# A change to a kernel

A Trainium2 kernel in Tile. Each change is traced through the code before it is run; then its result is given, and at the end why.

## The inputs

From the reference program:

~~~python
D_MODEL = 1024
BATCH = 1
SEQ = 256
DEPTH = 2
HEAD_DIM = 64
FOX_HEADS = 8
FOX_WIDTH = FOX_HEADS * HEAD_DIM
DIFF_HEADS = 4
DIFF_QK_WIDTH = DIFF_HEADS * 2 * HEAD_DIM
DIFF_V_DIM = 2 * HEAD_DIM
DIFF_V_WIDTH = DIFF_HEADS * DIFF_V_DIM
IN_SPLIT_SIZES = (FOX_WIDTH, FOX_WIDTH, FOX_WIDTH, FOX_HEADS, DIFF_QK_WIDTH, DIFF_QK_WIDTH, DIFF_V_WIDTH, D_MODEL, D_MODEL)
IN_SPLIT_POINTS = tuple(int(p) for p in np.cumsum(IN_SPLIT_SIZES)[:-1])
N_IN = int(sum(IN_SPLIT_SIZES))
FOX_V_OFFSET = 2 * FOX_WIDTH
DIFF_V_OFFSET = 3 * FOX_WIDTH + FOX_HEADS + 2 * DIFF_QK_WIDTH
BLOCK_Q = 128
REL_BUCKETS = 32
REL_MAX_DISTANCE = 128
FGATE_BIAS_INIT = 3.0
D_FF = 2816
N_EXPERTS = 8
TOP_K = 2
D_FF_EXPERT = 3584
LN_EPS = 1e-5
SUBLN_EPS = 1e-5
DEEPNORM_ALPHA = (2.0 * DEPTH) ** 0.25
DEEPNORM_BETA = (8.0 * DEPTH) ** -0.25
N_DENSE = (DEPTH + 1) // 2
N_MOE = DEPTH // 2
kernel_name = 'hybrid_fox_diffattn_deepnorm_moe'
~~~

The reference program's inputs, by name, type and shape:

~~~text
x: float32 [1, 256, 1024]
ln_in_g: float32 [1024]
ln_in_b: float32 [1024]
w_in: float32 [2, 1024, 5128]
b_fgate: float32 [2, 8]
lam_q1: float32 [2, 64]
lam_k1: float32 [2, 64]
lam_q2: float32 [2, 64]
lam_k2: float32 [2, 64]
subln_g: float32 [2, 128]
w_branch_fox: float32 [2, 512, 1024]
w_branch_diff: float32 [2, 512, 1024]
w_out: float32 [2, 1024, 1024]
ln_mix_g: float32 [2, 1024]
ln_mix_b: float32 [2, 1024]
rel_bias: float32 [32, 4]
w_ffn_gate_up: float32 [1, 1024, 5632]
w_ffn_down: float32 [1, 2816, 1024]
w_router: float32 [1, 1024, 8]
w_expert_gate_up: float32 [1, 8, 1024, 7168]
w_expert_down: float32 [1, 8, 3584, 1024]
ln_ffn_g: float32 [2, 1024]
ln_ffn_b: float32 [2, 1024]
~~~

## The kernel

This version passes the check below. Parts that the changes do not touch are left out, as marked.

~~~python
import math
from contextlib import ExitStack
import numpy as np
import concourse.bass as bass
from concourse import mybir
F32 = mybir.dt.float32
F32R = mybir.dt.float32r
BF = mybir.dt.bfloat16
I32 = mybir.dt.int32
AF = mybir.ActivationFunctionType
OP = mybir.AluOpType
AX = mybir.AxisListType.X
D = 1024
S = 256
DEPTH = 2
KT = D // 128
FOX = 512
D_FF = 2816
FK = D_FF // 128
NE = 8
FE = 3584
ALPHA = (2.0 * DEPTH) ** 0.25
EPS = 1e-5
BIG = -1e30
C_FQ, C_FK, C_FV, C_FG = 0, 512, 1024, 1536
C_DQ, C_DK, C_DV, C_GA, C_GB = 1544, 2056, 2568, 3080, 4104
PW = 2048
FIXED = 7
# ... lines 29 to 36 stand in the diff
    dist = 255 - j
    n = np.maximum(dist, 0)
    large = 16 + (np.log(np.maximum(n, 1) / 16.0) / math.log(8.0) * 16.0).astype(np.int64)
    bucket = np.where(n < 16, n, np.minimum(large, 31))
    band = np.zeros((36, 384), np.float32)
    band[bucket, j] = (dist >= 0).astype(np.float32)
    band[32:36] = np.where(dist >= 0, 0.0, BIG).astype(np.float32)
    rows = np.zeros((128, 30), np.float32)
    rows[0:8, 0] = 1.0
    rows[8:16, 1] = 1.0
    rows[16:32, 2] = -1.0
    rows[16:24, 3] = 1.0
    rows[24:32, 4] = 1.0
    rows[0:16, 5] = 1.0
    for r in range(32):
        rows[r, 6 + (r % 2) * 4 + (r % 8) // 2] = 1.0
    rows[:, 14:22] = [7, 6, 5, 4, 3, 2, 1, 0]
    rows[:, 14 + FIXED] = -16.0 * S
    rows[:, 22:30] = SLOTS
    return band, rows
class Slot:
    def __init__(self, raw, size, load):
        self.raw, self.size, self.part = raw, size, {"h": [], "l": []}
        self.load = load
# ... lines 61 to 64 left out
class Packed:
    half = [slice(0, 64), slice(64, 128)]
    def __init__(self, body, name, place, slots, room, gates, acc, banks, rides=False):
        self.b, self.nc, self.rides = body, body.nc, rides
        self.name, self.place, self.slots, self.room = name, place, slots, room
        self.gates, self.acc = gates, acc
        self.bank, self.out_bank = banks
        self.parts = 128 // slots
        self.gate, self.hid = {}, {}
    def times(self, outs, x, w, first, last):
        return [(out, x, w.at("r", a, n), first, last) for out, a, n in outs]
    def go(self, products, loads):
        if self.rides:
            self.b.beside.append((products, loads))
        else:
            self.b.together(products, loads)
# ... lines 81 to 84 left out
    def up(self, p, ks, ws):
# ... lines 86 to 89 left out
        products = []
        for k, w in zip(ks, ws):
            for bk, (base, n) in zip(self.up_banks, cuts):
                outs = [(bk[self.slots * q:self.slots * (q + 1), :n], base + q * n, n) for q in range(self.parts)]
                products += self.times(outs, self.b.got[self.name][0](k), w, k == 0, k == KT - 1)
        self.go(products, [w.load for w in ws])
# ... lines 96 to 98 left out
    def up_end(self, p, bks, cuts):
        pool, _, _, gtag, gbufs = self.room
        for i, (bk, (base, n)) in enumerate(zip(bks, cuts)):
            if p % 2 == 0:
                self.gate[i] = pool.tile([128, 512], F32, name="gsilu", tag=gtag, bufs=gbufs)[:, :n]
                self.nc.scalar.activation(self.gate[i], bk[:, :n], AF.Silu)
            else:
                r = self.b.row_tile("rows")[:, :n]
                self.nc.vector.tensor_mul(r, bk[:, :n], self.gate[i])
                row = 512 * (WIDE[p][0] - 7) + base
                self.turn(r, slice(0, 128), n, [(row + q * n, q) for q in range(self.parts)])
    def turn(self, r, rows, n, places):
        tag, bufs = self.room[1:3]
        s = n // 128
        def f():
            tb = self.b.tp_bank()
# ... lines 115 to 124 left out
    def up_pair(self, c, k0, w):
        if k0 == 0:
            self.up_bank = self.bank()
        products = []
        for k in range(2):
            outs = [(self.up_bank[self.half[h ^ (c >= 6)]], 1024 * k + 512 * h, 512) for h in range(2)]
            products += self.times(outs, self.b.got[self.name][0](k0 + k), w, k0 + k == 0, k0 + k == KT - 1)
        self.go(products, [w.load])
        if k0 + 2 == KT:
            x = self.up_bank
            self.b.settling.append(lambda: self.pair_end(c, x))
    def pair_end(self, c, b):
        nc, half, (pool, _, _, gtag, gbufs) = self.nc, self.half, self.room
        if c < 8:
            s = pool.tile([128, 512], F32, name="gsilu", tag=gtag, bufs=gbufs)
            if c < 6:
                self.gate[c] = self.gate[c + 1] = s
                nc.scalar.activation(s, b, AF.Silu)
            else:
                self.gate[6] = s
                nc.scalar.activation(s[half[0]], b[half[1]], AF.Silu)
        if c >= 6:
            chunks = [(0, 0)] if c == 6 else [(c - 7, 1), (c - 6, 0)]
            r = self.b.row_tile("rows")
            for i, h in chunks:
                nc.vector.tensor_mul(r[half[h]], b[half[h]], self.gate[i][half[h]])
            self.turn(r, half[0] if c == 6 else slice(0, 128), 512, [(512 * i, h) for i, h in chunks])
    def downs(self):
        if self.parts == 2:
            groups = [(512 * i, 4) for i in range(4)] + [(3072, 2), (3328, 2), (2048, 4), (2560, 4)]
            return [[(r, s, j), (r, s, j + 1)] for r, s in groups for j in range(0, s, 2)]
        out = [[(512 * i, 4, j), (512 * i, 4, j + 1)] for i in range(4) for j in (0, 2)]
        for r in (2048, 2816):
            out += [[(r, 3, 0), (r, 3, 1)], [(r, 3, 2), (r + 384, 3, 2)], [(r + 384, 3, 0), (r + 384, 3, 1)]]
        return out
    def down(self, keys, w, first, last):
        if first:
            self.dn = self.bank()
        products = []
        if self.parts == 2:
            for i, (r, _, j) in enumerate(keys):
                outs = [(self.dn[self.half[h]], 1024 * i + 512 * h, 512) for h in range(2)]
                products += self.times(outs, self.hid[r, j], w, first and i == 0, last and i == 1)
        else:
            for h in range(2):
                for i, (r, _, j) in enumerate(keys):
# ... lines 171 to 209 stand in the diff
        self.b.split(*y, self.dn)
        def f():
            back = [[self.b.got[self.name][1][half[h], t * 128:(t + 1) * 128] for t in range(2)] for h in range(2)]
            for t in range(2):
                bks = [self.out_bank() for _ in half]
                self.b.in_turn([(bk, back[h][t], y[i][half[h]], i == 0, i == 1) for i in range(2) for h, bk in enumerate(bks)])
                for h, bk in enumerate(bks):
                    cs = slice(h * 512, h * 512 + 512)
                    nc.vector.scalar_tensor_tensor(self.acc[t][:, cs], bk, self.gates[t][:, self.place:self.place + 1], self.acc[t][:, cs],
                                                   op0=OP.mult, op1=OP.add)
        self.b.later_on(f)
class Body:
    def __init__(self, ctx, tc, a):
        self.tc, self.nc, self.a = tc, tc.nc, a
        self.const = ctx.enter_context(tc.tile_pool(name="const", bufs=1))
        self.keep = ctx.enter_context(tc.tile_pool(name="keep", bufs=2))
        self.dram = ctx.enter_context(tc.tile_pool(name="scr", bufs=1, space=bass.MemoryType.DRAM))
    def bank(self, tag, bufs):
        return self.ps.tile([128, 512], F32, name=tag, tag=tag, bufs=bufs)
    def side(self, ctx, name):
        return ctx.enter_context(self.tc.tile_pool(name=name, bufs=1, side="right", reuse_waits="tile"))
# ... lines 231 to 233 left out
    def mm_bank(self):
        return self.bank("mm", self.nb["mm"])
    def tp_bank(self):
        return self.bank("tp", self.nb["tp"])
    def aux_bank(self):
        return self.bank("aux", self.nb["aux"])
    def o_bank(self):
        return self.bank("o", self.nb["o"])
    def mm(self, out, lhsT, rhs, start, stop):
        self.made = self.nc.tensor.matmul(out, lhsT, rhs, start=start, stop=stop)
    def keep_busy(self, n, bank, behind=None):
        with ExitStack() as ctx:
            if behind:
                ctx.enter_context(self.tc.issue_after(behind.ins))
            for _ in range(n):
                self.mm(bank, self.onesb, self.onesb[:, None, :].to_broadcast([128, 4, 128]), True, True)
    def gran(self, name, dt=F32):
        return self.gp.tile([128, 1024], dt, name=name, tag="g", bufs=self.ng)
    def hgran(self, name, dt=F32):
        return self.wk.tile([128, 1024], dt, name=name, tag="hT", bufs=2)
    def hrow(self, name, dt=F32):
        return self.keep.tile([128, D], dt, name=name, tag="h", bufs=4)
    def weights_in(self, ctx, name, slots, size, parts, part):
        def pool(x):
            return ctx.enter_context(self.tc.tile_pool(name=name + x, bufs=1, reuse_waits="tile"))
        self.raws, self.parts = (slots, size), (parts, parts, part)
        self.one_raw, self.loads = None, 0
# ... lines 261 to 265 left out
    def raw(self):
        n, size = self.raws
# ... lines 268 to 273 left out
    def load(self, src):
        A, B = src.shape[1], src.shape[2]
        n, size = A * B, min(A * B, self.raws[1])
# ... lines 277 to 285 left out
    def piece(self, src, behind=None):
        A, B = src.shape[1], src.shape[2]
        raws = self.load(src)
        each = A * B // 2
        out, made = [], []
        for i in range(A * B // each):
            made.append([x.tile([128, self.parts[2]], F32R, name=p, tag=p, bufs=n) for p, n, x in zip(("whi", "wlo"), self.parts, (self.hi, self.pp))])
# ... lines 293 to 307 left out
    def slot(self, src, split=False):
        m, n = src.shape[1:]
        raw = self.raw()
        self.loaded = self.nc.sync.dma_start(raw[:, :m * n].rearrange("p (a b) -> p a b", b=n), src)
        w = Slot(raw, m * n, self.loaded)
        if split:
            for a in range(0, w.size, 1024):
                n = min(1024, w.size - a)
                both = [pool.tile([128, 1024], F32R, name="w" + p, tag="w" + p, bufs=4) for p, pool in (("hi", self.pp), ("lo", self.wp))]
                for p, x in zip("hl", both):
                    w.part[p].append(x)
                self.parted = self.split(both[0][:, :n], both[1][:, :n], raw[:, a:a + n])
        return w
# ... lines 321 to 334 left out
    def feat_wide(self, out, xT, k0, w, c0):
        both = xT[2]
# ... lines 337 to 340 left out
    def summed(self, out, bank, scale=1.0):
        x = self.wk.tile([128, 512], F32, name="sums", tag="sums", bufs=2)
        self.nc.scalar.activation(x, bank, AF.Copy, scale=scale)
# ... lines 344 to 361 left out
    def stream(self, name):
        both = [self.wk.tile([128, 4, 2, 256], F32R, name=f"{name}{half}", tag="hT", bufs=2) for half in range(2)]
# ... lines 364 to 376 left out
    def put_T_first(self, parts, src, tt):
# ... lines 378 to 382 left out
        first = self.nc.scalar.activation(cut[0], b3, AF.Copy)
# ... lines 384 to 389 left out
        for _ in range(3):
# ... lines 391 to 408 left out
    def ln_tile(self):
        return self.keep.tile([128, 2, 6], F32, name="ln_st", bufs=4)
    def ln_stats(self, r, st, hf):
        self.nc.vector.bn_stats(out=st[:, hf], in_=r[:, hf * 512:(hf + 1) * 512])
# ... lines 413 to 419 left out
        for _ in range(3):
# ... lines 421 to 431 left out
    def ln_apply(self, r, scale, gb, then):
        nc = self.nc
        mv, rstd = scale
        for hf in range(2):
            cs = slice(hf * 512, hf * 512 + 512)
# ... lines 437 to 449 left out
        gb = self.spread()
        self.keep_busy(3, idle, self.made)
        def pattern(name, shape, dt, base_val, cmp, fill, base, step, mult, tag=None, home=None):
# ... lines 453 to 455 left out
                x = (home or c).tile(shape, dt, name=name, **({"bufs": 1} if home else {}))
# ... lines 457 to 460 left out
        self.ident = pattern("ident", [128, 128], F32, 0.0, OP.not_equal, 1.0, 0, -1, 1)
# ... lines 462 to 493 left out
        self.rows = c.tile([128, 30], F32, name="rows")
# ... lines 495 to 498 left out
        gb = []
# ... lines 500 to 512 left out
        far = self.wk.tile([128, 512], F32, name="far", tag="p", bufs=2)
# ... lines 514 to 523 left out
        hi = self.at.tile([128, 4, 256], F32R, name="bias_h", bufs=1)
        lo = self.at.tile([128, 4, 256], F32R, name="bias_l", bufs=1)
# ... lines 526 to 747 left out
        gate = {}
        for nm, c0 in (("a", C_GA), ("b", C_GB)):
# ... lines 750 to 761 left out
        beside(fox(), (z for part in (proj("dk", C_DK, 1.0), proj("dq", C_DQ, 0.125), values()) for z in part), 0)
        beside(diff(), (z for i in range(4) for z in gating(i)), 0)
# ... lines 764 to 794 left out
        both = self.wk.tile([128, 512], F32, name="wrb", tag="p", bufs=2)[:, :128].rearrange("p (k i e) -> p k i e", i=2, e=8)
# ... lines 796 to 807 left out
    def out_norm(self, h, xT, w, nk, g, b, routed=False):
        gb = self.gb_load(g, b, (self.wk, "gb", 4))
        first = nk % 4
# ... lines 811 to 813 left out
        st = [self.ln_tile() for _ in range(2)]
# ... lines 815 to 818 left out
        def go(i, hf, t, part=None):
            k0, n = cuts[i]
            a, z = (0, n) if part is None else (part * n // 2, (part + 1) * n // 2)
            if i + a == 0:
                ps[t, hf] = self.aux_bank() if hf else self.mm_bank()
            last = k0 + z == nk
            self.tok(ps[t, hf], xT, k0 + a, pcs[i, hf][a:z], t, 0, 512, i + a == 0, last)
            if last:
                cs = slice(hf * 512, hf * 512 + 512)
                with self.tc.high_priority():
                    self.nc.vector.scalar_tensor_tensor(r[t][:, cs], h[t][:, cs], ALPHA, ps[t, hf], op0=OP.mult, op1=OP.add)
                    self.ln_stats(r[t], st[t], hf)
# ... lines 831 to 889 left out
        with self.tc.high_priority():
            self.hold = norm(0, self.ln_scale(st[0]))
            scale = self.ln_scale(st[1])
        self.first, self.late = None, self.hold
        norm(1, scale)
        return r, out[1]
    def ffn(self, xT):
# ... lines 897 to 899 left out
        for i in range(11):
# ... lines 901 to 906 left out
            if i == 0:
                pcs = [self.piece(w[:, :, c0:c0 + 256], self.hold if c0 else None) for c0 in (0, D_FF)]
                for t in range(2):
# ... lines 910 to 912 left out
                    s = self.wk.tile([128, 512], F32, name="silu", tag="p", bufs=2)
                    nc.scalar.activation(s[:, :256], b[:, :256], AF.Silu)
                    nc.vector.tensor_mul(s[:, :256], s[:, :256], b[:, 256:])
                    tb = self.tp_bank()
# ... lines 917 to 921 left out
            s, u = (self.wk.tile([128, 512], F32, name=x, tag=y, bufs=2) for x, y in (("silu", "p"), ("up", "p2")))
# ... lines 923 to 931 left out
            cs = slice((i % 2) * 512, (i % 2) * 512 + 512)
# ... lines 933 to 939 left out
    def route(self, lg):
        nc = self.nc
        V = nc.vector
        def small(name, shape, dt=F32):
# ... lines 944 to 968 left out
        place = small("place", [128, 8])
        V.tensor_reduce(place, cmp, axis=AX, op=OP.add)
        at = small("at", [128, 8, 8])
# ... lines 972 to 979 left out
        eid = by_place("eid", self.iota[:, 0:8])
        eidi = small("eidi", [128, 8], I32)
# ... lines 982 to 990 left out
        both = small("pos_t", [128, 2, 8, 8])
# ... lines 992 to 994 left out
        V.tensor_reduce(pos, both, axis=AX, op=OP.add)
# ... lines 996 to 1010 left out
        gates = [by_place(f"gate{t}", comb[:, t]) for t in range(2)]
# ... lines 1012 to 1014 left out
        overi = small("overi", [128, 8], I32)
# ... lines 1016 to 1020 left out
        yield gates, overi, mxi
    def one_hots(self, hot, wants):
        for t in range(2):
            at = 0
            for _, place, first, w in wants:
                x = self.nc.vector.tensor_scalar(hot[:, t, at:at + w], self.iota[:, first:first + w], self.pos[t][:, place:place + 1],
# ... lines 1027 to 1029 left out
    def gather(self, h, wants, bank, hot=None):
        self.flush()
        nc = self.nc
        W = sum(x[3] for x in wants)
        whole = hot is not None
        if not whole:
            hot = self.row_tile("hot")[:, :2 * W].rearrange("p (t s) -> p t s", s=W)
            self.one_hots(hot, wants)
        xs, cols, at = [], [], 0
        for name, place, first, w in wants:
            cols.append(slice(at, at + w))
            at += w
            if w == 128:
                xs.append([self.hgran("x" + p, F32R).rearrange("p (k s) -> p k s", s=128) for p in "hl"])
            else:
                xs.append(self.wk.tile([128, 8, w], F32, name="xs", tag=f"xs{name}", bufs=1))
        each = min(512 // W, 4)
        groups = [[k0, min(each, KT - k0), None] for k0 in range(0, KT, each)]
        for go in [groups] if whole else [[x] for x in groups]:
            for t in range(2):
                for x in go:
                    k0, n, bk = x
                    if t == 0:
                        x[2] = bk = bank()
                    for i in range(n):
                        self.mm(bk[:, i * W:(i + 1) * W], h[t][:, (k0 + i) * 128:(k0 + i + 1) * 128], hot[:, t],
                                t + i == 0, t == 1 and i == n - 1)
            for k0, n, bk in go:
                self.gathered(xs, wants, cols, bk, k0, n, W)
        for x, (name, place, first, w), cs in zip(xs, wants, cols):
            tb = self.tp_bank()
            rows = [hot[:, t, cs] for t in range(2)]
            if w < 128:
                many = self.row_tile("many")
                for t in range(2):
                    rows[t] = many[:, t * 128:(t + 1) * 128]
                    nc.vector.tensor_copy(rows[t].rearrange("p (a s) -> p a s", s=w),
# ... lines 1067 to 1072 stand in the diff
            else:
                back = self.wk.tile([128, 256], F32R, name="back", tag=f"back{name}", bufs=1)
                get = lambda kt, x=x: x[:, kt]
            nc.scalar.activation(back, tb[:, :256], AF.Copy)
            self.got[name] = get, back
    def gathered(self, xs, wants, cols, bk, k0, n, W):
        b3 = bk[:, :n * W].rearrange("p (k s) -> p k s", s=W)
        for x, (_, _, _, w), cs in zip(xs, wants, cols):
            if isinstance(x, list):
                self.split(*(y[:, k0:k0 + n] for y in x), b3[:, :, cs])
            else:
                self.nc.scalar.activation(x[:, k0:k0 + n], b3[:, :, cs], AF.Copy)
    def tile_mm(self, outs, x, w, flats, first, last):
        for n, out in enumerate(outs):
            for i, act in enumerate(x):
                for j, part in ((0, "h"), (1, "h")):
                    self.mm(out, act[j], w.at(part, flats[i] + n * 512, 512), first and i + j == 0, False)
        for n, out in enumerate(outs):
            for i, act in enumerate(x):
                self.mm(out, act[0], w.at("l", flats[i] + n * 512, 512), False, last and i == len(x) - 1)
    def together(self, products=(), loads=()):
        products, loads = list(products), list(loads)
        for p, l in self.beside:
            products += p
            loads += l
        self.beside = []
        if products:
            self.in_turn(products, loads)
    def settle(self):
        old, self.settling = self.settling, []
        for f in old:
            f()
    def in_turn(self, products, after=()):
        made = []
        for x in products:
            self.mm(*x)
            made.append(self.made.ins)
        for x in after:
            self.behind(made[0], x.ins, mybir.DependencyClass.Sync)
        for x, y in zip(made, made[1:]):
            self.behind(y, x, mybir.DependencyClass.NoSync)
    def behind(self, ins, other, kind):
        self.tc.add_manual_dep(ins, other.name, mybir.DependencyInfo(kind, mybir.DependencyReason.DATA), reason="order")
    def row_tile(self, name, dt=F32):
        return self.pk.tile([128, 512], dt, name=name, tag="rows", bufs=self.nrows)
    def later_on(self, f):
        self.put_off.append(f)
    def flush(self):
        old, self.put_off = self.put_off, []
        for f in old:
            f()
# ... lines 1124 to 1130 left out
    def job(self, wg, wd, name, side, gates, place, acc, banks):
        nc = self.nc
        gate, hid, dn = {}, {}, {}
        bank, out_bank = banks
        def hidden(i, s, bk):
            nc.vector.tensor_mul(s, s, bk)
            def f():
                tb = self.tp_bank()
# ... lines 1139 to 1148 left out
        def settled(chunks, bks):
            for i, bk in zip(chunks, bks):
                if i < 7:
                    gate[i] = self.pp.tile([128, 512], F32, name="silu", tag="silu", bufs=4)
# ... lines 1153 to 1155 left out
        def pair(c):
            for k0 in range(0, KT, 2):
                w = self.slot(wg(k0, 2, 512 * c, 1024), True)
                if k0 == 0:
                    bks = [bank() for _ in range(2)]
# ... lines 1161 to 1166 left out
        def wide(c, m):
            for k in range(KT):
                w = self.slot(wg(k, 1, 512 * c, 512 * m), True)
                if k == 0:
                    bks = [bank() for _ in range(m)]
# ... lines 1172 to 1176 left out
        def down(i, j):
            first, last = i + j == 0, i == 6 and j == 2
            keys = [(512 * i, 4, j), (512 * i, 4, j + 1)]
            w = self.slot(wd(keys), True)
            if first:
                dn.update((hf, bank()) for hf in range(2))
            self.tile_mm([dn[hf] for hf in range(2)], [hid[i, j], hid[i, j + 1]], w, (0, 1024), first, last)
            if side:
                side.go(side.down(keys, w, first, last), [w.load])
                if last:
                    self.settling.append(side.end)
            self.step()
        def end():
            ys = []
            for hf in range(2):
                y = [self.pp.tile([128, 512], F32R, name="y", tag="silu", bufs=4) for _ in range(2)]
                self.split(*y, dn[hf])
                ys.append(y)
            def f():
                for hf, y in enumerate(ys):
                    cs = slice(hf * 512, hf * 512 + 512)
                    for t in range(2):
                        bk = out_bank()
                        for i, part in enumerate(y):
                            self.mm(bk, self.got[name][1][:, t * 128:(t + 1) * 128], part, i == 0, i == 1)
                        nc.vector.scalar_tensor_tensor(acc[t][:, cs], bk, gates[t][:, place:place + 1], acc[t][:, cs],
                                                       op0=OP.mult, op1=OP.add)
# ... lines 1204 to 1210 left out
                    yield from wide(c, m)
        def downs():
            for i in range(7):
                for j in (0, 2):
                    down(i, j)
                    if i == 6 and j == 2:
                        end()
                    yield 1
        return ups(), downs()
    wanted = [("7", 7, 0, 32), ("0", 0, 0, 128), ("far", 0, 128, 64)]
    def plain_job(self, wg, wd, tile, tail, ready=()):
        def ups():
            for p, (c, m) in enumerate(WIDE):
                for k in range(0, KT, 2):
                    ks = (k, k + 1)
                    tile.up(p, ks, [ready[p, i] if (p, i) in ready else self.slot(wg(i, 1, 512 * c, 512 * m)) for i in ks])
                    self.flush()
                    self.settle()
# ... lines 1229 to 1252 stand in the diff
        first, routing = routing
        nc, a, tc = self.nc, self.a, self.tc
        wg = a["w_expert_gate_up"][0]
        wd = a["w_expert_down"][0]
        def weights(e):
            sg = wg[bass.ds(e, 1)].rearrange("o (k p) n -> p (o k) n", p=128)
            sd = wd[bass.ds(e, 1)]
            def down(keys, c0=0, n=D):
                (r, s, j), (r1, _, j1) = keys[0], keys[-1]
                if r1 == r:
                    return sd[:, r:r + 128 * s].rearrange("o (p s) n -> p (o s) n", s=s)[:, j:j1 + 1, c0:c0 + n]
                return sd[:, r:r1 + 128 * s].rearrange("o (g p s) n -> p (o g) s n", p=128, s=s)[:, :, j, c0:c0 + n]
            return lambda k0, nk, c0, n: sg[:, k0:k0 + nk, c0:c0 + n], down
        self.banks(ctx, "experts_ps", mm=4, tp=2, aux=2)
        pool = self.pk = self.wk
        self.ahead(self.wp, "raw", RING, self.tiles[:2 * KT - AHEAD] + self.tiles[2 * KT:RING + AHEAD])
        eidi = next(routing)
        self.put_off, self.nrows = [], 5
# ... lines 1271 to 1287 stand in the diff
                    if place == 0:
                        side = Packed(self, "far", 0, 64, (self.pp, "far", 4, "gfar", 3), gates, acc, banks, rides=True)
                    up, down = self.job(*weights(eid[place]), name, side, gates, place, acc, banks)
                else:
                    tile = Packed(self, name, place, SLOTS[place], (pool, "near", 4, "gsilu", 3), gates, acc, banks)
                    up, down = self.plain_job(*weights(eid[place]), tile, place == places[-1], self.ready if place == 7 else ())
                yield from up
                for n, z in enumerate(down):
                    if n == 4 and k + 1 < len(places) and places[k + 1] in groups:
                        self.gather(h, groups[places[k + 1]], self.tp_bank)
                    yield z
        def merge(x, y, parts, lead):
            i = j = 0
            ends = [(sum(p[0] for p in parts[:n + 1]), sum(p[1] for p in parts[:n + 1])) for n in range(len(parts))]
            at = (0, 0)
            for n, (ex, ey) in enumerate(ends):
                ly = ey - (lead if n == len(ends) - 1 else 0)
                while i < ex or j < ey:
                    if i < ex and (i - at[0]) * (ly - at[1]) <= (j - at[1]) * (ex - at[0]):
                        i += 1
                        yield next(x)
                    else:
                        j += 1
                        yield next(y)
                at = ex, ey
        big = chain((0, 1, 2), (self.mm_bank, self.tp_bank))
        small = chain((7, 6, 5, 4, 3), (self.aux_bank, self.tp_bank))
        self.gather(h, self.wanted[:1], self.mm_bank, first[:, :, :32])
        def both_chains():
            for i in range(KT):
                if i == 4:
                    self.gather(h, self.wanted[1:], self.mm_bank, first[:, :, 32:])
                yield next(small)
            self.front.close()
            self.pp = self.side(self.later, "parts")
            yield from merge(big, small, MERGE, 8)
        for n, z in enumerate(both_chains()):
# ... lines 1325 to 1344 stand in the diff
                self.later_on(spreads.pop(0))
            if n == 14:
                with tc.issue_after(self.parted[0].ins):
# ... lines 1348 to 1354 stand in the diff
                mv = self.keep.tile([128, 2], F32, name="ln_mv")
                nc.vector.bn_aggr(out=mv, in_=st)
                mvs.append(mv)
# ... lines 1358 to 1371 stand in the diff
        nc.gpsimd.memset(one, 1.0)
        oner = self.wk.tile([1, 128], F32R, name="one_row_r", bufs=1)
        nc.vector.tensor_copy(oner, one)
        gb = [[self.pp.tile([128, 512], F32, name="ln_gb", tag="far", bufs=4) for _ in range(2)] for _ in range(2)]
        spreads = []
        for row, xs in zip((g, b), gb):
            for hf, x in enumerate(xs):
                nc.sync.dma_start(x[0:1], row[None, hf * 512:(hf + 1) * 512])
                def f(x=x):
                    parts = [self.row_tile("parts", F32R)[0:1] for _ in range(2)]
                    self.split(*parts, x[0:1])
                    def spread():
                        bk = self.tp_bank()
                        self.in_turn([(bk, oner, p, i == 0, i == 1) for i, p in enumerate(parts)])
                        nc.scalar.activation(x, bk, AF.Copy)
                    self.later_on(spread)
                spreads.append(f)
        return gb, spreads
    def overflow(self, h, gates, overi, most, weights, eid, acc):
        nc, tc = self.nc, self.tc
        with tc.If(most > 0):
            for place, base in enumerate(SLOTS):
                more = nc.values_load(overi[0:1, place:place + 1], min_val=-S, max_val=S)
                for n in range(2 if place == 7 else 1):
                    with tc.If(more > 128 * n):
                        self.rest(h, self.pos, gates, weights(eid[place]), place, base + 128 * n, acc)
    def rest(self, h, pos, gates, w, place, base, acc):
        nc = self.nc
        wg, wd = w
        col = self.wk.tile([128, 2], F32, name="o_col", bufs=1)
        hot = []
        hb = self.tp_bank()
        for t in range(2):
            nc.vector.tensor_scalar(col[:, t:t + 1], pos[t][:, place:place + 1], -float(base), None, op0=OP.add)
            x = self.pp.tile([128, 512], F32, name="o_hot", tag="silu", bufs=4)
# ... lines 1407 to 1415 stand in the diff
                kt = 4 * q + i
                for t in range(2):
                    self.mm(bk[:, i * 128:(i + 1) * 128], h[t][:, kt * 128:(kt + 1) * 128], hot[t][:, :128],
                            t == 0, t == 1)
            nc.scalar.activation(xT[:, q * 512:(q + 1) * 512], bk, AF.Copy)
        hT = []
        for c in range(7):
            bks = []
            for c0 in (512 * c, FE + 512 * c):
                bk = self.mm_bank()
                for kt in range(KT):
                    raw = self.pp.tile([128, 512], F32, name="o_raw", tag="gfar", bufs=3)
                    nc.sync.dma_start(raw, wg(kt, 1, c0, 512).rearrange("p k n -> p (k n)"))
                    self.mm(bk, xT[:, kt * 128:(kt + 1) * 128], raw, kt == 0, kt == KT - 1)
                bks.append(bk)
            s = self.pp.tile([128, 512], F32, name="silu", tag="silu", bufs=4)
            nc.scalar.activation(s, bks[0], AF.Silu)
            nc.vector.tensor_mul(s, s, bks[1])
            tb = self.tp_bank()
            s3 = s.rearrange("q (p s) -> q s p", s=4)
            for i in range(4):
                nc.tensor.transpose(tb[:, i * 128:(i + 1) * 128], s3[:, i], self.ident)
            x = self.pp.tile([128, 512], F32, name="o_h", tag="eh", bufs=self.neh)
            nc.scalar.activation(x, tb, AF.Copy)
            hT.append(x)
        for hf in range(2):
            dn = self.tp_bank()
            for i in range(28):
                raw = self.pp.tile([128, 512], F32, name="o_raw", tag="gfar", bufs=3)
                nc.sync.dma_start(raw, wd([(512 * (i // 4), 4, i % 4)], 512 * hf, 512).rearrange("p k n -> p (k n)"))
                self.mm(dn, hT[i // 4][:, i % 4 * 128:(i % 4 + 1) * 128], raw, i == 0, i == 27)
            cs = slice(hf * 512, hf * 512 + 512)
            y = self.row_tile("o_y")
            nc.scalar.activation(y, dn, AF.Copy)
            for t in range(2):
                bk = self.mm_bank()
                self.mm(bk, back[:, t * 128:(t + 1) * 128], y, True, True)
                nc.vector.scalar_tensor_tensor(acc[t][:, cs], bk, gates[t][:, place:place + 1], acc[t][:, cs],
                                               op0=OP.mult, op1=OP.add)
    def run(self):
        with ExitStack() as early, ExitStack() as later, ExitStack() as front:
            with ExitStack() as ctx:
                self.ng = 11
                self.weights_in(ctx, "dense_w", 5, PW, 6, PW // 2)
                self.wk = ctx.enter_context(self.tc.tile_pool(name="dense", bufs=2))
# ... lines 1461 to 1465 left out
            with ExitStack() as ctx:
                self.neh = 7
                self.weights_in(ctx, "experts_w", RING, PW, 0, 0)
                self.wk = ctx.enter_context(self.tc.tile_pool(name="experts", bufs=2, reuse_waits="tile"))
                self.moe(ctx, h, routing, self.a["ln_ffn_g"][1], self.a["ln_ffn_b"][1])
    def dense(self):
# ... lines 1472 to 1477 left out
        xs = []
# ... lines 1479 to 1482 left out
        gb = self.setup()
        tt, hT = self.stream("hT")
        st = [self.ln_tile() for _ in range(2)]
        with self.tc.manual_schedule(engines={mybir.EngineType.DVE}):
            for hf in range(2):
                self.ln_stats(xs[0], st[0], hf)
            for t in range(2):
                scale = self.ln_scale(st[t])
                splits = []
                self.ln_apply(xs[t], scale, gb, lambda hf: splits.append(self.put_T_first([tt[p, hf] for p in "hl"], xs[t][:, hf * 512:(hf + 1) * 512], t)))
                first = [self.applied, self.gb_last]
                for hf in range(2):
                    last = splits[hf]()
# ... lines 1496 to 1500 left out
        self.late = last
        for l in range(DEPTH):
# ... lines 1503 to 1508 left out
            if l == 0:
                fT = self.ffn(hT)
                wd = a["w_ffn_down"][0].rearrange("(k p) n -> p k n", p=128)
# ... lines 1512 to 1517 left out
def kernel(**inputs):
# ... lines 1519 to 1523 left out
    band, rows = constants()
# ... lines 1525 to 1533 left out
~~~

## The check

Each version is built for the chip and then run in the instruction-level simulator with its race detector on. The run must end, and the outputs must be finite and agree with the reference within bounds. A version can fail by a data race, a semaphore race, a deadlock, NaN or inf, wrong values, a read of memory that it has not written, or a refusal by the build. The simulator fills memory that was never written with NaN and refuses most reads of bytes that still belong to an earlier tile. Tile gives a tile its slot at its first write; tiles of one tag take their slots in the order in which the code first writes them, while other ready work may be reordered; a deadlock over slots is found when the kernel is built.

## Change 1, to the kernel above

~~~diff
--- before.py
+++ after.py
@@ -29,8 +29,8 @@
 SLOTS = [192, 128, 128, 64, 64, 32, 32, 32]
 UPS = (0, 6, 2, 8, 4, 10, 12)
 RING, AHEAD = 8, 9
-BRANCH, LEAD = 2, 6
-MERGE = ((42, 47), (50, 14), (42, 46))
+MERGE = ((42, 47), (50, 14), (42, 45))
+BRANCH, LAST = 96, "3"
 WIDE = ((0, 4), (7, 4), (4, 3), (11, 3))
 def constants():
     j = np.arange(384)
@@ -171,39 +171,69 @@
                     q = 2 * h + i
                     products += self.times([(self.dn[32 * q:32 * q + 32], 1024 * i + 512 * h, 512)], self.hid[r, j], w, first, last)
         return products
-    def last_y(self, bank):
-        y = self.b.pp.tile([128, 512], F32, name="y", tag="gfar", bufs=3)
-        self.nc.scalar.activation(y, bank, AF.Copy)
-        return y
+    def seed(self):
+        b = self.b
+        self.sums = [[b.mm_bank() for _ in range(2)] for _ in range(2)]
+        for n, bank in enumerate(self.sums[1]):
+            x = b.pp.tile([128, 512], F32, name="seed", tag="silu", bufs=4)
+            c = 512 + 256 * n
+            for t in range(2):
+                self.nc.scalar.activation(x[:, t * 256:t * 256 + 256], self.acc[t][:, c:c + 256], AF.Copy)
+            b.mm(bank, b.ident, x, True, False)
+    def gated(self, hi, src, lo=None):
+        gate = self.b.slot_gate
+        self.nc.scalar.activation(hi, src, AF.Copy, scale=gate)
+        if lo is not None:
+            self.nc.vector.scalar_tensor_tensor(lo, src, gate, hi.bitcast(F32), op0=OP.mult, op1=OP.subtract)
+        return hi, lo
     def last(self, keys, ws, st):
         nc, b, half = self.nc, self.b, self.half
-        back = b.got[self.name][1].bitcast(F32)
-        y = self.last_y(self.dn)
-        bks = [[b.mm_bank() for _ in range(2)] for _ in range(2)]
-        for t in range(2):
-            b.in_turn([(bks[h][t], back[half[h], t * 128:(t + 1) * 128], y[half[h]], True, False) for h in range(2)])
-        def products(x, ks, w, first, last):
+        back = b.got[self.name][1]
+        cols = [slice(t * 128, t * 128 + 128) for t in range(2)]
+        two = [slice(t * 256, t * 256 + 256) for t in range(2)]
+        (a0, a1), (sb, sc) = self.sums
+        def row():
+            return b.row_tile("y", F32R)
+        def far(dt):
+            return b.pp.tile([128, 512], dt, name="y", tag="gfar", bufs=3)[:, :256]
+        def products(outs, ks, w, first, last):
             out = []
             for i, (r, _, j) in enumerate(ks):
-                out += self.times([(x[half[i % 2]], 512 * i, 512)], self.hid[r, j], w, first and i < 2, last and i >= len(ks) - 2)
+                for x, c0, n, size in outs:
+                    out += self.times([(x[half[i % 2]][:, :n], size * i + c0, n)], self.hid[r, j], w, first and i < 2, last and i >= len(ks) - 2)
             b.in_turn(out, [w.load])
-        def give(h, t, y):
-            cs = slice(h * 512, h * 512 + 512)
-            b.mm(bks[h][t], back[:, t * 128:(t + 1) * 128], y, False, True)
-            nc.vector.scalar_tensor_tensor(self.acc[t][:, cs], bks[h][t], self.gates[t][:, self.place:self.place + 1], self.acc[t][:, cs],
-                                           op0=OP.mult, op1=OP.add)
-            b.ln_stats(self.acc[t], st[t], h)
+        y = self.gated(row(), self.dn, row())
         with b.tc.manual_schedule(engines={mybir.EngineType.PE}):
-            xs = [b.aux_bank() for _ in range(2)]
-            products(xs[0], keys, ws[0], True, True)
-            y0 = self.last_y(xs[0])
-            products(xs[1], keys[:2], ws[1], True, False)
-            give(0, 0, y0)
-            products(xs[1], keys[2:], ws[2], False, True)
-            y1 = self.last_y(xs[1])
-            give(0, 1, y0)
-            for t in range(2):
-                give(1, t, y1)
+            x = b.aux_bank()
+            products([(x, 0, 512, 512)], keys[:4], ws[0], True, False)
+            out = []
+            for i, z in enumerate(y):
+                for t, s in enumerate((a0, a1)):
+                    out.append((s, back[half[0], cols[t]], z[half[0]], i == 0, False))
+                    out += [(s[:, two[t]], back[half[1], cols[t]], z[half[1]][:, two[n]], False, False) for n, s in enumerate((sb, sc))]
+            b.in_turn(out)
+            products([(x, 0, 512, 512)], keys[4:], ws[1], False, True)
+            y = self.gated(row(), x, row())
+            xs = [b.tp_bank() for _ in two]
+            both = [(xs[n], 256 * n, 256, 512) for n in range(2)]
+            products(both, keys[:2], ws[2], True, False)
+            products(both, keys[2:4], ws[3], False, False)
+            b.in_turn([(s, back[:, cols[t]], z, False, i == 1) for t, s in enumerate((a0, a1)) for i, z in enumerate(y)])
+            for t, s in enumerate((a0, a1)):
+                nc.vector.tensor_add(self.acc[t][:, :512], s, self.acc[t][:, :512])
+                for c in range(2):
+                    nc.vector.bn_stats(out=st[t][:, c], in_=self.acc[t][:, two[c]])
+            products([(xs[0], 0, 256, 256)], keys[4:], ws[4], False, True)
+            y = self.gated(far(F32R), xs[0][:, :256], far(F32R))
+            products([(xs[1], 0, 256, 256)], keys[4:], ws[5], False, True)
+            b.in_turn([(sb[:, two[t]], back[:, cols[t]], z, False, t == 1 and i == 1) for t in range(2) for i, z in enumerate(y)])
+            y = self.gated(far(F32), xs[1][:, :256])[0]
+            b.in_turn([(sc[:, two[t]], back[:, cols[t]].bitcast(F32), y, False, t == 1) for t in range(2)])
+            for n, s in enumerate((sb, sc)):
+                for t in range(2):
+                    nc.vector.bn_stats(out=st[t][:, 2 + n], in_=s[:, two[t]])
+        return [(t, slice(0, 512), self.acc[t][:, :512]) for t in range(2)] + [
+            (t, slice(512 + 256 * n, 768 + 256 * n), s[:, two[t]]) for n, s in enumerate((sb, sc)) for t in range(2)]
     def end(self):
         nc, half = self.nc, self.half
         y = [self.b.row_tile("y", F32R) for _ in range(2)]
@@ -1067,6 +1097,11 @@
                                           hot[:, t, None, cs].to_broadcast([128, 128 // w, w]))
             for t in range(2):
                 nc.tensor.transpose(tb[:, t * 128:(t + 1) * 128], rows[t], self.ident)
+            if name == LAST:
+                for t in range(2):
+                    self.mm(tb[:, 256:257], rows[t], self.gates[t][:, place:place + 1], t == 0, t == 1)
+                self.slot_gate = self.wk.tile([128, 1], F32, name="slot_gate", bufs=1)
+                nc.vector.tensor_copy(self.slot_gate, tb[:, 256:257])
             if w == 128:
                 back = self.wk.tile([128, 256], F32R, name="back", tag="backb", bufs=2)
                 get = [lambda kt, g=g: g[:, kt] for g in x]
@@ -1229,24 +1264,27 @@
                     yield 1
         def downs():
             loads = tile.downs()
-            ends = 11 if tail else 13
-            keys = loads[12] + loads[13]
-            ready = {}
+            ends = 9 if tail else 13
             for i in range(0, ends + 1, 2):
-                if tail and i == BRANCH:
-                    ready = {n: self.slot(wd(loads[n])) for n in range(i, i + LEAD)}
-                    self.branch()
-                ws = [ready[n] if n in ready else self.slot(wd(loads[n])) for n in (i, i + 1)]
-                tile.go([y for n, w in enumerate(ws) for y in tile.down(loads[i + n], w, i + n == 0, i + n == ends)],
-                        [w.load for w in ws])
+                ws = [self.slot(wd(loads[n])) for n in (i, i + 1)]
+                made = [tile.down(loads[i + n], w, i + n == 0, i + n == ends) for n, w in enumerate(ws)]
+                if tail and i >= 4:
+                    for y, w in zip(made, ws):
+                        tile.go(y, [w.load])
+                else:
+                    tile.go(made[0] + made[1], [w.load for w in ws])
                 if i == 12:
                     self.settling.append(tile.end)
                 self.flush()
                 self.settle()
+                if tail and i == 4:
+                    tile.seed()
                 yield 1
             if tail:
-                late = [self.slot(wd(keys, 0, 512))] + [self.slot(wd(loads[n], 512, 512)) for n in (12, 13)]
-                tile.last(keys, late, self.last_st)
+                first, last = (loads[n] + loads[n + 1] for n in (10, 12))
+                late = [self.slot(wd(keys, c0, n)) for keys, c0, n in
+                        ((first, 0, 512), (last, 0, 512), (first[:2], 512, 512), (first[2:], 512, 512), (last, 512, 256), (last, 768, 256))]
+                self.sums = tile.last(first + last, late, self.last_st)
                 yield 1
         return ups(), downs()
     def moe(self, ctx, h, routing, g, b):
@@ -1271,17 +1309,19 @@
         acc = []
         gates = []
         eid = {}
-        self.got, self.beside, self.settling = {}, [], []
+        self.got, self.beside, self.settling, self.gates = {}, [], [], gates
         groups = {6: [("6", 6, 0, 32), ("5", 5, 0, 32), ("4", 4, 0, 64), ("3", 3, 0, 64)]}
         for place in (1, 2):
             groups[place] = [(str(place), place, 0, 128)]
+        def expert(place):
+            if place == 7:
+                eid[place] = FIXED
+            elif place not in eid:
+                with tc.issue_after(self.loaded.ins):
+                    eid[place] = nc.sync.value_load(eidi[0:1, place:place + 1], min_val=0, max_val=NE - 1)
         def chain(places, banks):
             for k, place in enumerate(places):
-                if place == 7:
-                    eid[place] = FIXED
-                else:
-                    with tc.issue_after(self.loaded.ins):
-                        eid[place] = nc.sync.value_load(eidi[0:1, place:place + 1], min_val=0, max_val=NE - 1)
+                expert(place)
                 name = str(place)
                 if place < 3:
                     side = None
@@ -1325,20 +1365,21 @@
             if n == 6:
                 both, overi, mxi = next(routing)
                 gates += both
-            if n == 70:
+            if n == 60:
+                for place in range(NE):
+                    expert(place)
                 early, (most,) = nc.values_load_multi_w_load_instructions(mxi[0:1, 0:1], min_val=-S, max_val=S)
                 order = ctx.enter_context(ExitStack())
                 for x in early:
                     if x.ins.engine in (mybir.EngineType.DVE, mybir.EngineType.Activation):
                         order.enter_context(tc.issue_after(x.ins))
-                def branch():
-                    while self.put_off:
-                        self.flush()
-                    self.overflow(h, gates, overi, most, weights, eid, acc)
-                self.branch = branch
-                self.last_st = [self.ln_tile() for _ in range(2)]
-            if n == 72:
+                self.last_st = [self.keep.tile([128, 4, 6], F32, name="last_st", bufs=2) for _ in range(2)]
+            if n == 62:
                 order.close()
+            if n == BRANCH:
+                while self.put_off:
+                    self.flush()
+                self.overflow(h, gates, overi, most, weights, eid, acc)
             if n == 160:
                 gb, spreads = self.spread_rows(g, b)
             if n > 160 and n % 4 == 0 and spreads:
@@ -1348,7 +1389,6 @@
                     for t in range(2):
                         acc.append(self.hrow(f"acc{t}"))
                         nc.scalar.activation(acc[t], h[t], AF.Copy, scale=ALPHA)
-        cells = [(t, hf, slice(hf * 512, hf * 512 + 512)) for t in range(2) for hf in range(2)]
         with tc.manual_schedule(engines={mybir.EngineType.DVE}):
             mvs = []
             for st in self.last_st:
@@ -1358,14 +1398,17 @@
             ves = [self.keep.tile([128, 1], F32, name="ln_ve") for _ in mvs]
             for mv, ve in zip(mvs, ves):
                 nc.vector.tensor_scalar(ve, mv[:, 1:2], EPS, None, op0=OP.add)
-            todo = list(cells)
+            todo = list(self.sums)
             for n, rs in enumerate(zip(*[self.rsqrt_steps(ve) for ve in ves])):
                 if n > 0 and todo:
-                    t, hf, cs = todo.pop(0)
-                    nc.vector.scalar_tensor_tensor(acc[t][:, cs], acc[t][:, cs], mvs[t][:, 0:1], gb[0][hf], op0=OP.subtract, op1=OP.mult)
-            for t, hf, cs in cells:
-                nc.vector.scalar_tensor_tensor(acc[t][:, cs], acc[t][:, cs], rs[t], gb[1][hf], op0=OP.mult, op1=OP.add)
-                nc.sync.dma_start(a["out"][t * 128:(t + 1) * 128, cs], acc[t][:, cs])
+                    t, cs, src = todo.pop(0)
+                    hf = cs.start // 512
+                    nc.vector.scalar_tensor_tensor(acc[t][:, cs], src, mvs[t][:, 0:1], gb[0][hf][:, cs.start - 512 * hf:cs.stop - 512 * hf], op0=OP.subtract, op1=OP.mult)
+            for hf in range(2):
+                for t in range(2):
+                    cs = slice(hf * 512, hf * 512 + 512)
+                    nc.vector.scalar_tensor_tensor(acc[t][:, cs], acc[t][:, cs], rs[t], gb[1][hf], op0=OP.mult, op1=OP.add)
+                    nc.sync.dma_start(a["out"][t * 128:(t + 1) * 128, cs], acc[t][:, cs])
     def spread_rows(self, g, b):
         nc = self.nc
         one = self.wk.tile([1, 128], F32, name="one_row", bufs=1)
@@ -1407,9 +1450,9 @@
             nc.vector.tensor_scalar(x[:, :128], self.iota[:, :128], col[:, t:t + 1], None, op0=OP.is_equal)
             nc.tensor.transpose(hb[:, t * 128:(t + 1) * 128], x[:, :128], self.ident)
             hot.append(x)
-        back = self.wk.tile([128, 256], F32, name="o_back", tag="backb", bufs=2)
+        back = self.row_tile("o_back")[:, :256]
         nc.vector.tensor_copy(back, hb[:, :256])
-        xT = self.hgran("o_xT")
+        xT = self.pp.tile([128, 1024], F32, name="o_xT", tag="whi", bufs=4)
         for q in range(2):
             bk = self.mm_bank()
             for i in range(4):
~~~

### Trace

1. The diff, hunk by hunk.
 - Constants: `MERGE` ends in 45, `BRANCH, LAST = 96, "3"`, `LEAD` goes.
 - `Packed`: `last_y` goes. `seed` (four mm banks, tag silu), `gated` and a new `last` (rows, gfar, one aux and two tp banks) arrive.
 - `gather`: a matmul into `tb[:, 256:257]` and a `slot_gate` [128,1].
 - `plain_job`: the tail's `ends` is 9, six late slots.
 - `moe`: `expert()`, values loaded at n=60, overflow at n=96, `last_st` [128,4,6], final norm over `self.sums`.
 - `rest`: `back` moves to tag rows, `xT` to pp tag whi.

2. Do the merge counts fit? A plain expert yields 16 ups and 7 downs. The tail has i=0,2,4,6,8 plus one, so 6 downs. Small totals 4·23+22 = 114; less the 8 taken first, 106 = 47+14+45. This agrees.

3. Is big work in flight at n=96? Eight small yields come first, so n=96 is the 89th merge yield, the last of segment one (42+47). Expert 0 by `pair` gives 7·4+14 = 42, the segment's share. Its last step needs 41·47 ≤ 42j, so j=46, and small's 47th yield follows. That is an up of expert 5, which runs `together` (empties `beside`), `flush` (big `end`'s f) and `settle` (`side.end`). The branch then flushes side's f. Expert 1 has not started. The ups order sits in left-out lines, but 42 agrees with the constant.

4. Which tiles does `rest` compete with there? Expert 1 was gathered at down 4 of expert 0, so its two `hT` tiles and a `backb` tile are live. The old `self.hgran("o_xT")` would need a third hT slot; the new code uses whi (4 of [128,1024] in pp), whose split parts are consumed. `o_back` and `o_y` take two of five rows, and pending turns were flushed. silu needs 3 of 4, eh 7 of 7 after expert 0's hidden tiles are done, gfar cycles 3. mm banks from expert 0 and side are read out by their splits. Expert 5 holds aux banks, which `rest` never asks for. No slot cycle appears.

5. Are values present? `gates` fills at n=6. The group with "3" is gathered at down 4 of place 7, small yield about 20, so `self.gates[t]` exists. `expert(place)` fills every `eid` at n=60, before overflow at 96. `acc` exists from n=14.

6. `slot_gate`: `rows[t]` is [128 tokens, 128], the 64 slots twice, so the output is each slot's gate on both halves. The start flag at t=0 clears bits, not the transposed data (the Trainium skill's PSUM page), and nothing accumulates on columns 0:256. Column 256 gets start, then add. DVE and ACT reads of tb share one tile, which Tile serializes.

7. Is `seed` early, missing later adds to acc? In segment three ly = 45−8 = 37, so big finishes with 8 small yields left: 2 ups, 6 downs. Big's last f is flushed in an up; expert 4's end was settled in its own last down and its f flushed in an up after it; overflow ran at 96. Seed follows tail i=4. Only the tail expert itself remains, so the snapshot of columns 512:1024 is complete.

8. Banks for the tail. sums[1] is written in `seed`, sums[0] first in `last`; four mm in all, big's being finished. `self.dn` and x are the two aux. xs take two tp. Eight banks, and no other mm or tp user is left, the spreads having been handed out by about n=176.

9. Start flags. `b.mm(bank, b.ident, x, True, False)` covers 512 columns and all partitions, so later False writes to `sb[:, two[t]]` add. a0 and a1 start with z hi over 128×512. x starts both halves with `first and i < 2`; xs[n] likewise with ws[2], then ws[3] False, ws[4]/ws[5] last. Stop only on the last column range occurs in `gather` too, and the skill says it has no hardware effect.

10. Row tiles: half[0] products write a0/a1 while half[1] products write sb/sc, so two different row tiles never hit one bank side by side. The later `back[:, cols[t]]` uses all rows and overlaps both.

11. Indices. loads[10]+loads[11] are (2048,4,0..3), loads[12]+[13] are (2560,4,0..3). Slots: 4·512=2048, 2048, 2·512, 2·512, 4·256, 4·256; offsets `size * i + c0` stay within, up to 512+256+256=1024 in ws[2]. Six late slots fit a ring of 8 and are consumed in order under manual PE order.

12. `gated`: ACT reads PSUM with a pointer scale; DVE reads one PSUM tensor, the SBUF gate and hi. Legal. Rows used: 4 of 5; gfar used: 2 F32R plus 1 F32 = 3. The fp32 y multiplies back bitcast to F32, so dtypes pair. No slot is wanted before its release.

13. Arithmetic: half 0 of dn is columns 0:512 (to a), half 1 columns 512:1024, split by `two[n]` to sb/sc. Later y has even and odd keys on the halves and full `back` sums them. The gate is applied once. acc[:, :512] gets one `tensor_add`. Stats: chunks 0,1 from acc, 2,3 from the banks, each 256 wide, all four written before `bn_aggr`.

14. Does the final loop process every cell? `todo` now has 6 cells and one pops per step from n=1, so `rsqrt_steps` must yield at least 7 times. Its body is left out, so this stays open. A shorter generator would leave columns un-normalised. Nothing printed shows it short.

15. Final norm operands: for the four cells of `sb` and `sc`, in0 from PSUM, gb slice `cs.start - 512 * hf` gives 0:256 or 256:512. The write-back then covers 512 per (hf,t), all filled if step 14 holds. Space growth is 192 bytes of `last_st` plus a [128,1].

16. Forecast: no fault is shown. The riskiest access is the overflow block in mid-kernel, closed by the 42+47 boundary and by the moves of `back` and `xT`. Next is the unseen step count of `rsqrt_steps`, then the seeded banks, closed by the full-bank start matmul.

Verdict before the run: it passes the check (chance of passing: 77 in 100).

### Result

The version passed the check. It also gave the right result on a Trainium2 chip.

## Why change 1 passed

A near version deadlocked:

~~~text
DeadlockException: Deadlock detected!
Tile o_back_8449 (needed by I-8423, BassTileConditionalBlock from kernel.py::1411) is waiting for a slot of tag 'backb' of pool 'experts' (bufs=2); only 1 of that tag's slots is held (by back_7973), but this control-flow block can't start until as many are free as its body uses.
If the tiles on a line above must be live at the same time, raise bufs= for their tag or give some of them another tag.
  line 1548, in kernel: with _tile.TileContext(nc, schedule_with_timeline_sim=True) as tc:
~~~

From that version to this one (the hunks that bear on the fault; 4 others are left out):

~~~diff
--- before.py
+++ after.py
@@ -1427,5 +1451,5 @@
             nc.tensor.transpose(hb[:, t * 128:(t + 1) * 128], x[:, :128], self.ident)
             hot.append(x)
-        back = self.wk.tile([128, 256], F32, name="o_back", tag="backb", bufs=2)
+        back = self.row_tile("o_back")[:, :256]
         nc.vector.tensor_copy(back, hb[:, :256])
         xT = self.pp.tile([128, 1024], F32, name="o_xT", tag="whi", bufs=4)
~~~

The easiest place to break is the overflow block, which now stands mid-kernel at `n == BRANCH`. At that point expert 1 is already gathered, so its `back`, tag `backb`, `bufs=2`, is held and is read only at expert 1's end, after the block.

The near version kept `back = self.wk.tile([128, 256], F32, name="o_back", tag="backb", bufs=2)`. Its message says one slot was held by `back_7973`, likely expert 1's tile. It then states the deciding rule: a control-flow block cannot start until as many slots are free as its body uses. `rest` is traced nine times, so the body likely uses both slots, while expert 1's release comes later.

`back = self.row_tile("o_back")[:, :256]` moves the tile to tag `rows`, with `nrows` 5. The `put_off` loop before `overflow` emits the pending work first, and no long-lived holder of `rows` is printed. `o_xT` had already left `hT` for `whi` in the near version, so the remaining lines of that diff do not bear on this deadlock.

In the tail, `b.mm(bank, b.ident, x, True, False)` starts the whole of `sb` and `sc`, so later writes without start add. The first product into `a0` and `a1` starts those banks.

The trace in hindsight. Steps 3 and 4 decided it: the branch falls between experts 0 and 1, and `back` and `xT` avoid the held tags.

Step 4 is false in "`o_back` and `o_y` take two of five rows": each `rest` writes three row tiles, one `o_back` and two `o_y`, 27 over nine calls. "silu needs 3 of 4" counts only live tiles: each call writes nine, and the message's rule asks for all the slots that the body uses, likely four. The step gave no reason why one held `backb` slot of two would block.

The pass settles step 14: `rsqrt_steps` yields at least seven times, enough for six cells. That step rested on left-out lines, and step 3 partly did, for the order of the ups. The pass also bears out step 4's conclusion that no slot deadlock appears, but not its counts.

To carry over. When a conditional block moves to where other work is live, compare for each tag the slots that the new tiles of its whole body use with those free at that point, as the message has it for `backb`, and not merely the tiles live at once.
